# A change to a kernel

A Trainium2 kernel in Tile. Each change is traced through the code before it is run; then its result is given, and at the end why.

## The inputs

From the reference program:

~~~python
D_MODEL = 1024
BATCH = 1
SEQ = 128
DEPTH = 1
DEC_BATCH = 1
DEC_SEQ = 1024
PAST_LEN = 128
GRID_W = 64
MLA_HEADS = 8
Q_LORA = 384
KV_LORA = 256
QK_NOPE = 64
QK_ROPE = 32
V_DIM = 64
QK_SCALE = (QK_NOPE + QK_ROPE) ** -0.5
QBLK = 128
ROPE_BASE = 10000.0
HG_HEADS = 8
HG_DK = 64
HG_DV = 64
CHUNK = 16
D_FF = 2816
EPS = 1e-6
N_MOD = 9
MLA_W = MLA_HEADS * V_DIM
HG_KW = HG_HEADS * HG_DK
HG_W = HG_HEADS * HG_DV
IN_SPLITS = (Q_LORA, KV_LORA, QK_ROPE, HG_KW, HG_KW, HG_KW, HG_W, HG_W, D_MODEL, D_MODEL)
D_IN = Q_LORA + KV_LORA + QK_ROPE + 3 * HG_KW + 2 * HG_W + 2 * D_MODEL
kernel_name = "hybrid_mla_hgrn2_prefix_dit_step"
_drawn_inputs = setup_inputs
def setup_inputs(seed: int = 0) -> dict:
    key = jax.random.key(seed)
    ks = list(jax.random.split(key, 32))
    D = D_MODEL
    def nrm(shape, s=1.0):
        return s * jax.random.normal(ks.pop(), shape, jnp.float32)
    def gain(shape):
        return 1.0 + nrm(shape, 0.1)
    return {
        "x_prompt": nrm((BATCH, SEQ, D)),
        "x_sample": nrm((DEC_BATCH, DEC_SEQ, D)),
        "cache_ckv": nrm((DEC_BATCH, DEPTH, PAST_LEN, KV_LORA)),
        "cache_krope": nrm((DEC_BATCH, DEPTH, PAST_LEN, QK_ROPE)),
        "state_hgrn": nrm((DEC_BATCH, DEPTH, 2, HG_HEADS, HG_DK, HG_DV), 0.5),
        "c": nrm((DEC_BATCH, D)),
        "c_ctx": nrm((D,)),
        "w_ada": nrm((DEPTH, D, N_MOD * D), 0.5 * D ** -0.5),
        "b_ada": nrm((DEPTH, N_MOD * D), 0.01),
        "norm_g": gain((DEPTH, 3, D)),
        "ffn1_w1": nrm((DEPTH, D, D_FF), D ** -0.5),
        "ffn1_w3": nrm((DEPTH, D, D_FF), D ** -0.5),
        "ffn1_w2": nrm((DEPTH, D_FF, D), D_FF ** -0.5),
        "ffn2_w1": nrm((DEPTH, D, D_FF), D ** -0.5),
        "ffn2_w3": nrm((DEPTH, D, D_FF), D ** -0.5),
        "ffn2_w2": nrm((DEPTH, D_FF, D), D_FF ** -0.5),
        "w_in": nrm((DEPTH, D, D_IN), D ** -0.5),
        "q_norm_g": gain((DEPTH, Q_LORA)),
        "w_qb": nrm((DEPTH, Q_LORA, MLA_HEADS * (QK_NOPE + QK_ROPE)), Q_LORA ** -0.5),
        "kv_norm_g": gain((DEPTH, KV_LORA)),
        "w_kvb": nrm((DEPTH, KV_LORA, MLA_HEADS * (QK_NOPE + V_DIM)), KV_LORA ** -0.5),
        "w_up_attn": nrm((DEPTH, MLA_W, D), MLA_W ** -0.5),
        "hg_gamma": nrm((2, DEPTH + 1, HG_KW), 0.5),
        "hg_norm_g": gain((DEPTH, HG_DV)),
        "w_up_rec": nrm((DEPTH, HG_W, D), HG_W ** -0.5),
        "w_out": nrm((DEPTH, D, D), D ** -0.5),
        "final_g": gain((D,)),
    }
def setup_inputs(seed=0):
    import zlib
    import numpy as np
    out = dict(_drawn_inputs(seed))
    spreads = {}
    factors = {'cache_ckv': 8.0,
     'cache_krope': 8.0,
     'state_hgrn': 8.0,
     'b_ada': 2.716,
     'q_norm_g': 8.0,
     'w_qb': 2.747,
     'hg_norm_g': 5.551}
    for name, (base, spread) in spreads.items():
        noise = np.random.default_rng([zlib.crc32(name.encode()), seed]).standard_normal(out[name].shape)
        drawn = base * np.exp(spread * noise) if base else spread * noise
        out[name] = __import__('jax').numpy.asarray(drawn.astype(out[name].dtype))
    for name, factor in factors.items():
        out[name] = (out[name] * factor).astype(out[name].dtype)
    return out
~~~

## The kernel

This version passes the check below. Parts that the changes do not touch are left out, as marked.

~~~python
from contextlib import ExitStack
from functools import partial
from itertools import chain
import concourse.bass as bass
import concourse.tile as tile
from concourse import mybir
from concourse.bass import ts
F32 = mybir.dt.float32
F32R = mybir.dt.float32r
BF16 = mybir.dt.bfloat16
U8 = mybir.dt.uint8
AF = mybir.ActivationFunctionType
# ... lines 13 to 16 left out
P = 128
D = 1024
KT = D // P
TL = 1024
TC = 128
T = TL + TC
# ... lines 23 to 30 left out
H = 8
# ... lines 32 to 35 left out
QW = T // 4
QUARTERS = [(q * QW, (q + 1) * QW) for q in range(4)]
# ... lines 38 to 45 left out
    lo, hi = span(c)
# ... lines 47 to 69 left out
REC = (QUARTERS[1][0], QUARTERS[2][1])
class Trunk:
    def __init__(self, tc, a, o):
        self.tc, self.nc, self.a, self.o = tc, tc.nc, a, o
    def run(self):
        self.part, self.mode, self.chunks, self.bg = {}, "ffn1", ORDER, iter(())
        nc, tc, a = self.nc, self.tc, self.a
        with ExitStack() as st:
            self.cp = st.enter_context(tc.tile_pool(name="cp", bufs=1))
            self.wp = st.enter_context(tc.tile_pool(name="wp", bufs=1))
            self.tp = st.enter_context(tc.tile_pool(name="tp", bufs=27))
            self.dp = st.enter_context(tc.tile_pool(name="dp", bufs=1, space=DRAM))
# ... lines 82 to 96 left out
    def start(self):
# ... lines 98 to 103 left out
        raw = [self.wide("raw0")[:, :D].rearrange("p (k m) -> p k m", k=KT) for _ in range(2)]
# ... lines 105 to 114 left out
        ws = [self.hl(raw[j], [P, KT, P], nc.vector, pin) for j in range(2)]
        for _ in self.ada_pe(1, wada, pin):
# ... lines 117 to 119 left out
        ps = {u: self.bank(("up", "dn")[i // 3], "ps") for i, u in enumerate(units)}
# ... lines 121 to 145 left out
    def tt(self, dt, name):
        return self.tp.tile([P, TW], dt, tag="T", name=name)
# ... lines 148 to 181 left out
    def ffn_pools(self, st):
# ... lines 183 to 185 left out
        self.fp = st.enter_context(tc.tile_pool(name="fp", bufs=1, reuse_waits="tile"))
        self.pp = st.enter_context(tc.tile_pool(name="pp", bufs=1, space=PSUM, reuse_waits="tile"))
    def hl(self, raw, shape, eng=None, pin=lambda i: i, home=None):
        if home == "half":
            wh, wl = [[self.half(n, F32R)[:, : D // 2] for _ in range(2)] for n in ("wxh", "wxl")]
            for v in range(2):
                src = raw[:, 0, ts(v, D // 2)]
                self.nc.scalar.copy(wh[v], src)
                self.nc.gpsimd.tensor_sub(wl[v], src, wh[v])
            return wh, wl
        if home == "pieces":
            wh, wl = [self.wp.tile(shape, F32R, tag=t, bufs=3, name=t) for t in ("wh", "wl")]
            for v in range(2):
                k = slice(4 * v, 4 * v + 4)
                self.nc.scalar.copy(wh[:, k], raw[:, k])
                self.nc.vector.tensor_sub(wl[:, k], raw[:, k], wh[:, k])
            return wh, wl
        if home == "low":
            wh, wl = [self.wp.tile(shape, F32R, tag=t, bufs=3, name=t) for t in ("wh", "wl")]
            self.nc.scalar.copy(wh, raw)
            n = shape[1] // 2
            for v in range(2):
                k = ts(v, n)
                self.nc.vector.tensor_sub(wl[:, k], raw[:, k], wh[:, k])
            return wh, wl
        if home:
            wh, wl = [home(n)[:, :D].rearrange("p (o d) -> p o d", o=1) for n in ("wxh", "wxl")]
        else:
            wh = self.wp.tile(shape, F32R, tag="wh", bufs=3, name="wh")
            wl = self.wp.tile(shape, F32R, tag="wl", bufs=3, name="wl")
        pin(self.nc.scalar.copy(wh, raw))
        pin((eng or self.nc.gpsimd).tensor_sub(wl, raw, wh))
        return wh, wl
    def load_w(self, src, kt, m, pin=lambda i: i, home=None):
        raw = self.wp.tile([P, kt, m], F32, tag="raw", bufs=2, name="raw")
        pin(self.nc.sync.dma_start(raw, src))
        return self.hl(raw, [P, kt, m], None, pin, home)
    def ada_pe(self, m, buf, pin=lambda i: i):
        nc, a = self.nc, self.a
        ps = self.pp.tile([P, 256], F32, tag="ps1", bufs=1, name="adap")
# ... lines 226 to 241 left out
        row = self.fp.tile([P, 256], F32, tag="hf", bufs=self.hfb, name="adar")
# ... lines 243 to 253 left out
    def ada_sum(self, ms, cb, w2, small):
        nc, a = self.nc, self.a
        HD = D // 2
# ... lines 257 to 259 left out
        ws = [w2[:, :HD], w2[:, HD : 2 * HD]]
        units = [(h, i, k) for h in range(2) for i in range(len(ms)) for k in range(KT)]
        def load(n):
            h, i, k = units[n]
            nc.sync.dma_start(ws[n % 2], a["w_aT"][ms[i] - 2, k, :, ts(h, HD)])
        cs = None
        for n, (h, i, k) in enumerate(units):
            if not i and not k:
                cs = [cb() if cb else self.half("cb")[:, :HD] for _ in range(2)]
                row = [self.half("row")[:, :HD] for _ in range(2)] if cb else cs
                for s in range(2):
                    nc.sync.dma_start(row[s], a["cr"][s : s + 1, ts(h, HD)].to_broadcast([P, HD]))
                if not n:
                    load(0)
# ... lines 274 to 276 left out
            if n + 1 < len(units):
                load(n + 1)
            for s in range(2):
                o = acc[:, i, h, k, s : s + 1]
                self.tc.keep_in_program_order(
                    nc.vector.scalar_tensor_tensor(junk, ws[n % 2], 1.0, cs[s], ALU.mult, ALU.mult, accum_out=o)
# ... lines 283 to 304 left out
    def alloc_h(self):
        hl = [(self.tt(F32R, f"xh{k}"), self.tt(F32R, f"xl{k}")) for k in range(KT)]
        self.xh, self.xl = zip(*hl)
    def shift(self):
        for k in range(KT):
            sh = self.modt[:, 0, k, :]
            hi, lo = [t[:, k % 4, QW : QW + 2] for t in self.B[QS[0]][k // 4]]
# ... lines 312 to 315 left out
    def rstd(self, r, ps, w=CW, out=None):
        nc = self.nc
        n = QW if self.mode == "ffn2" else CW
        if w > n:
            t = self.half("rt")[:, :w]
        else:
            t = self.fp.tile([P, n], F32, tag="hf", bufs=self.hfb, name="rt")[:, :w]
        nc.scalar.activation(r, ps, AF.Ln, bias=self.epst)
# ... lines 324 to 327 left out
    def stat(self, c, k):
        nc = self.nc
        lo, hi = span(c)
        cs, n = slice(lo, hi), hi - lo
        sq = self.fp.tile([P, n], F32, tag="hf", bufs=self.hfb, name="sq")
        nc.scalar.activation(sq, self.x[k][:, cs], AF.Square)
        if k == 0:
            self.part[c] = self.bank("up", "acc", n)
# ... lines 336 to 339 left out
    def norm(self, c, i):
        nc = self.nc
        lo, hi = span(c)
        cs = slice(lo, hi)
        rs = self.rs[:, cs]
        if self.mode != "mix":
            rs = self.bank("ps1", "rsp", hi - lo)
# ... lines 347 to 353 left out
        for k in range(KT):
            t = self.fp.tile([P, hi - lo], F32, tag=self.nt[0], bufs=self.nt[1], name="xn")
            if last:
# ... lines 357 to 364 left out
                continue
# ... lines 366 to 379 left out
    def place(self, c):
        q = c[0] // QW
        r = int(q in PAIRS[1])
        return q, r, PAIRS[r].index(q)
    def stat_first(self, c, k, pin):
        nc = self.nc
        cs = slice(c * CW, (c + 1) * CW)
        xv, acc = self.x[k][:, cs], self.rs[:, cs]
        sq = acc if k == 0 else self.fp.tile([P, CW], F32, tag="hf", bufs=self.hfb, name="sq")
# ... lines 389 to 391 left out
    def stat_three(self, pin):
        nc = self.nc
        ps = [self.bank(t, "nps", CW) for t in ("st", "up", "dn")]
# ... lines 395 to 402 left out
        lo, hi = span(c)
        ps = self.pp.tile([P, hi - lo], F32, tag=self.st[0], bufs=self.st[1], name="nps")
        rs = self.rs[:, lo:hi]
        self.nc.tensor.matmul(ps, self.ones, rs, start=True, stop=True)
        self.rstd(rs, ps, hi - lo, out)
    def split(self, q, k, pin):
        nc = self.nc
        for lo, hi, s in segs(QUARTERS[q]):
            g = self.gs[:, 0, k, s : s + 1]
            xv = self.x[k][:, lo:hi]
            hv, lv = [t[:, k % 4, lo - q * QW : hi - q * QW] for t in self.B[q][k // 4]]
            pin(nc.scalar.activation(hv, xv, AF.Identity, scale=g))
            pin(nc.vector.scalar_tensor_tensor(lv, xv, g, hv, ALU.mult, ALU.subtract))
    def mm3(self, ps, terms, start=True, stop=True, pin=lambda i: i):
        nc = self.nc
        n = len(terms)
        for i, (wh, wl, xh, xl) in enumerate(terms):
            pin(nc.tensor.matmul(ps, wh, xh, start=start and i == 0, stop=False))
            pin(nc.tensor.matmul(ps, wh, xl, start=False, stop=False))
            pin(nc.tensor.matmul(ps, wl, xh, start=False, stop=stop and i == n - 1))
    def dense(self, w, c, tag, bufs, m=P):
# ... lines 424 to 429 left out
    def dense_g(self, w, c, tag, bufs, m=P):
        wh, wl = w
        ps = self.pp.tile([m, CW], F32, tag=tag, bufs=bufs, name=tag)
        cs = slice(c * CW, (c + 1) * CW)
        terms = [(wh[:, k], wl[:, k], self.xh[k][:, cs], self.xl[k][:, cs]) for k in range(KT)]
        self.mm3(ps, terms[:4], stop=False)
        yield
        self.mm3(ps, terms[4:], start=False)
        return ps
    def down(self, ws, hs, gm, c, m, tag="dn", bufs=3):
        nc = self.nc
        lo, hi = span(c)
        cs = slice(lo, hi)
        ps = self.pp.tile([P, hi - lo], F32, tag=tag, bufs=bufs, name=tag)
        self.mm3(ps, [(wh, wl, hh[:, cs], hl[:, cs]) for (wh, wl), (hh, hl) in zip(ws, hs)])
# ... lines 445 to 453 left out
    def down_group(self, w2, fs, hs, gm, ws=None):
        ws = ws or [self.load_w(w2[f], 1, D) for f in fs]
        for m in range(KT):
            for c in self.chunks:
                self.down([(rows(wh, m), rows(wl, m)) for wh, wl in ws], hs, gm, c, m)
# ... lines 459 to 461 left out
    def down_last(self, w2, fs, hs, gm, nxt):
# ... lines 463 to 466 left out
        ws = [self.load_w(w2[fs[i]], 1, D, home=spare if i == 3 else None) for i in o]
        hs = [hs[i] for i in o]
        if nxt == 3:
            self.down_final(ws, hs, gm)
# ... lines 471 to 477 left out
        for c in self.chunks:
            cs = slice(*span(c))
            for m in range(KT):
                self.down([(rows(wh, m), rows(wl, m)) for wh, wl in ws], hs, gm, c, m)
# ... lines 482 to 485 left out
            for _ in tail:
                pass
            tail = self.norm(c, nxt)
        self.tail = tail
    def down_final(self, ws, hs, gm):
# ... lines 491 to 493 left out
        for lo, hi in FINAL:
# ... lines 495 to 498 left out
            def terms(m):
                w = [(rows(wh, m), rows(wl, m)) for wh, wl in ws]
                return [(wh, wl, hh[:, lo:hi], hl[:, lo:hi]) for (wh, wl), (hh, hl) in zip(w, hs)]
            if first:
                for m in range(3):
                    early[m] = self.pp.tile([P, n], F32, tag="dn", bufs=3, name="dn")
                    self.mm3(early[m], terms(m)[:3], stop=False, pin=pin)
            for m in range(KT):
                if m in early:
                    ps = early[m]
                    self.mm3(ps, terms(m)[3:], start=False, pin=pin)
                else:
                    ps = self.pp.tile([P, n], F32, tag="dn", bufs=3, name="dn")
                    self.mm3(ps, terms(m)[:2], stop=False, pin=pin)
                    if last and m == 2:
                        next(fin)
                    self.mm3(ps, terms(m)[2:], start=False, pin=pin)
# ... lines 516 to 523 left out
                if last and m > 3:
                    pend.append(sq)
                    if m == 4:
                        stat = self.pp.tile([P, n], F32, tag="up", bufs=3, name="nps")
# ... lines 528 to 530 left out
                if m > 5 and pend:
                    pin(nc.tensor.matmul(stat, self.ones, pend.pop(0), start=False, stop=False))
                if not (last and m == 2):
                    for _ in range(steps[m]):
                        next(fin, None)
            if last:
                for i, sq in enumerate(pend):
# ... lines 538 to 540 left out
                for _ in range(3):
                    next(fin)
                next(own)
                for _ in chain(fin, own):
                    pass
            else:
                fin = self.final(lo, hi, pin)
    def final(self, lo, hi, pin, ps=None):
# ... lines 549 to 553 left out
        pin(nc.scalar.activation(r, ps, AF.Ln, bias=self.epst))
# ... lines 555 to 566 left out
    def mixer_consts(self):
        nc, a, cp = self.nc, self.a, self.cp
        self.mask = cp.tile([P, 4, G], U8, name="mask")
        mf = self.tt(F32, "maskf")[:, : 4 * G]
# ... lines 571 to 575 left out
        nc.vector.memset(self.onesb[64:128, 64:128], 1.0 / 64)
        self.onesq = cp.tile([P, P], F32, name="onesq")
        nc.vector.memset(self.onesq, 1.0 / 384)
        self.onesk = cp.tile([P, P], F32, name="onesk")
        nc.vector.memset(self.onesk, 1.0 / 256)
    def mixer(self):
        nc, tc = self.nc, self.tc
        dram = lambda n, sh: self.dp.tile(sh, F32, name=n)
# ... lines 584 to 590 stand in the diff
            self.st, self.nt, self.hfb = ("sm", 3), ("t", 3), 2
            self.hgrn()
        with ExitStack() as st:
            self.kp = self.fp = st.enter_context(tc.tile_pool(name="kp", bufs=1, reuse_waits="tile"))
            self.pp = st.enter_context(tc.tile_pool(name="pp", bufs=1, space=PSUM, reuse_waits="tile"))
            self.attn()
    def proj(self, w, c, m=P):
        return self.dense(w, c, "mm", self.mmb, m)
    def proj_g(self, w, c):
        return self.dense_g(w, c, "mm", self.mmb)
    def sigm(self, ps):
        s = self.fp.tile([P, CW], F32, tag="sg", bufs=3, name="sg")
        self.nc.scalar.activation(s, ps, AF.Sigmoid)
        return s
    def proj_f(self, i, h, out):
        nc = self.nc
        fs = out["f"] = self.tt(F32, "fs")
        nc.vector.memset(fs[64:P, 0:1], 1.0)
        w = self.load_w(self.a["w_in"][i], KT, P, home="pieces" if h == 0 else "low")
# ... lines 610 to 618 left out
    def proj_q(self, i, out):
        q = out["q"] = self.tt(F32, "q")
        w = self.load_w(self.a["w_in"][i], KT, P, home="pieces" if i == 2 else "low")
# ... lines 622 to 626 left out
    def proj_v(self, i, out):
        nc = self.nc
        V = out["V"] = self.tt(F32, "V")
        w = self.load_w(self.a["w_in"][i], KT, P, home="pieces" if i == 3 else "low")
        for c in ORDER:
# ... lines 632 to 634 left out
            self.later.append(partial(self.turn_v, out, c, t))
            yield
    def turn_v(self, out, c, t):
# ... lines 638 to 640 left out
        self.nc.scalar.copy(out["V"][:, c * CW : (c + 1) * CW], pt)
# ... lines 642 to 649 left out
    def proj_gate(self, i, p, pair):
# ... lines 651 to 653 left out
        w = self.load_w(self.a["w_in"][i], KT, P, home="low")
        sq = self.tt(F32, "osq")[:, :T]
        nc.scalar.activation(sq, oT[:, :T], AF.Square)
        held, normed = [], []
        def norm():
# ... lines 659 to 661 left out
            normed.append(1)
# ... lines 663 to 667 left out
        self.later.append(norm)
        for c in ORDER:
# ... lines 670 to 675 left out
            else:
                held.append(f)
            yield
    def proj_sg(self, j):
        w = self.load_w(self.a["w_in"][20 + j], KT, P, home="low")
        for c in ORDER:
            s = self.sigm((yield from self.proj_g(w, c)))
            self.nc.sync.dma_start(self.sg[j // KT, j % KT][:, c * CW : (c + 1) * CW], s)
            yield
    def hgrn(self):
# ... lines 686 to 696 left out
        heads = [{} for _ in range(H)]
        pairs = [{} for _ in range(4)]
# ... lines 699 to 705 left out
        def scan_of(h):
            p = h // 2
            if h % 2 == 0:
                pairs[p]["o"] = self.tt(F32, "oT")
            d = heads[h]
            d["pair"] = pairs[p]
            d["h"], d["QP"], d["As"] = h, self.tt(F32, "QP"), {}
            d["Gall"] = self.fp.tile([P, 9], F32, tag="Gall", bufs=2, name="Gall")
            return d
        def work_of(h):
            p = h // 2
            work = feed(h + 1) if h + 1 < H else []
            if h and h % 2 == 0:
                work = work + [sgs.pop(), sgs.pop()] + [self.proj_gate(5 * p - 1, p - 1, pairs[p - 1])]
            while len(work) < 4 - (h == 3) + (h == H - 1):
                work.append(sgs.pop())
            return chain(*work)
        pre = iter(())
        for i, _ in enumerate(weave(feed(0))):
# ... lines 725 to 732 left out
            if i == 13:
                for t in self.A1 + [self.A2] + list(self.kr.values()):
                    pin(nc.vector.memset(t, 0.0))
            next(pre, None)
        for _ in pre:
            pass
        self.group()
        work = chain.from_iterable(map(work_of, range(H)))
        old = cur = out = last = None
        for p in range(H * NCH + 1):
# ... lines 743 to 746 left out
            if p + 1 < H * NCH:
                h1, n1 = divmod(p + 1, NCH)
                while min(heads[h1].get("nf", 0), pairs[h1 // 2].get("nq", 0)) <= n1:
                    next(work)
# ... lines 751 to 753 left out
            def slots(k):
                for _ in range(k):
                    next(work, None)
# ... lines 757 to 759 left out
            self.group(old, cur, old, out)
            slots(2 + p % 2)
            self.group(cur, out, old)
            out = None
            if p and n == 0:
                out = self.scan_out(last if h < H else d)
                next(out)
            slots(2)
# ... lines 768 to 778 stand in the diff
        nc = self.nc
        fs, q, QP, hh = d["f"], d["pair"]["q"], d["QP"], d["h"] % 2
        A, B = slice(0, 64), slice(64, P)
        c0 = b * CW
        X, Y = self.XY
        tmp = self.tmp
        fv = fs[:, c0 : c0 + CW].rearrange("p (n e) -> p n e", e=8)
        kk = tmp("kk")
        nc.scalar.activation(kk[A], fs[A, c0 : c0 + CW], AF.Copy, scale=-1.0, bias=1.0)
# ... lines 788 to 792 left out
        for out, pos, off, eng in ((X, (2, 1, 0), 1, nc.vector), (Y, (4, 5, 6, 7), 0, nc.gpsimd)):
            for n, o in enumerate(pos):
# ... lines 795 to 823 left out
    def scan_lev(self, d, b):
# ... lines 825 to 829 left out
        if b == ORDER[0]:
            d["dS"] = self.fp.tile([P, 9, 64], F32, tag="dS", bufs=2, name="dS")
            S = d["S"] = self.fp.tile([P, 8, 64], F32, tag="S", bufs=2, name="S")
# ... lines 833 to 851 left out
        diag = list(zip(diag, diag))
        pair = (A, lv()), (B, lv())
        products(pair, Kb, Qb, diag)
        for dst, mi, (_, ps) in zip((A1, A2), (0, 1), pair):
# ... lines 856 to 863 left out
        for li, m in enumerate((8, 16, 32, 64)):
# ... lines 865 to 876 left out
            for r, eng, t, side, tt in (
# ... lines 878 to 881 left out
            ):
                v = hm(t, m)[r, :, side]
                eng.tensor_tensor(v, v, bc(tt[r], m), ALU.mult)
# ... lines 885 to 889 left out
            if m == 16:
                Ad = tmp("Ad", 2, (P, 3, G))
                nc.vector.tensor_add(Ad, A1, A2)
                for u, _ in diag:
# ... lines 894 to 902 left out
        V = d["pair"]["V"]
        assert d["pair"]["nv"] > ORDER.index(b)
        pd = self.pp.tile([P, 3, 64], F32, tag="sm", bufs=3, name="dS")
        for j in range(3):
            for r in (A, B):
                v = V[:, (3 * b + j) * P + 64 * hh : (3 * b + j) * P + 64 * hh + 64]
                nc.tensor.matmul(pd[r, j], kT[:, j, r], v, start=True, stop=True)
        nc.scalar.copy(dS[:, 3 * b : 3 * b + 3], pd)
    def scan_out(self, d):
        nc = self.nc
        h, V, QP, Gall, S, dS = d["h"], d["pair"]["V"], d["QP"], d["Gall"], d["S"], d["dS"]
# ... lines 914 to 921 left out
        for pairs, lows, highs in (((3, 4), (2, 5)), (2, 4), (4, 6)), (((1, 6), (0, 7), (8,)), (0, 2), (6, 9)):
            po = self.pp.tile([P, 3, P], F32, tag="sm", bufs=3, name="po")
            at = lambda t: po[A, t - lows[0]] if t < lows[1] else po[B, t - highs[0]]
            for pair in pairs:
                for t in pair:
                    w = V[:, t * P + off : t * P + off + 64]
# ... lines 928 to 938 left out
        cs = slice(c * CW, (c + 1) * CW)
        ps = self.pp.tile([P, CW], F32, tag="sm", bufs=3, name="ops")
# ... lines 941 to 943 left out
    def attn(self):
# ... lines 945 to 954 left out
        with tc.tile_pool(name="np", bufs=1, reuse_waits="tile") as self.fp:
            rope = self.tt(F32, "rope")[:, :TL]
# ... lines 957 to 982 left out
            rec, sums = self.rec_half(), self.rec_sums()
            k0, k1, k2 = self.normed(39, 2, self.onesk, self.kg, put_k)
            r0, r1, r2 = self.rope_key(rope, krs, krf, ktc)
            for i, u in enumerate((k0, k1, k0, k2, k1, r0, r1, k2, r2)):
                next(u)
                if i > 3:
                    next(rec)
            prev = iter(())
            qn = [(self.tt(F32R, f"qnh{i}"), self.tt(F32R, f"qnl{i}")) for i in range(3)]
            qu = self.normed(36, 3, self.onesq, self.qg, put_q)
            kv = self.load_kv0()
            for u in qu:
                next(u)
                next(rec, None)
# ... lines 997 to 1000 left out
            KT_ = [(self.tt(F32R, f"kth{i}"), self.tt(F32R, f"ktl{i}")) for i in range(4)]
            for i in range(4):
                for v in range(2):
                    (nc.vector.tensor_copy if (i + v) % 2 else nc.scalar.copy)(KT_[i][v][R1, :T], krs[v][R1])
            next(sums)
            for _ in self.keys(0, ck, ckc, KT_[0:2], ktc[0:2], kv[0], ("mm", 3)):
                next(sums)
            next(prev, None)
        with tc.tile_pool(name="ap", bufs=1, reuse_waits="tile") as self.fp:
            self.heads(qn, ck, ckc, KT_, ktc, rope, kv[1], sums)
# ... lines 1011 to 1022 stand in the diff
        vset = lambda h: Vs[h // 2 % 2]
        def keys(p):
            m = 2 * p % 4
            return self.keys(p, ck, ckc, KT_[m : m + 2], ktc[m : m + 2])
        queries = lambda h: self.queries(h, qn, rope, Q[h % 2], qc)
        values = lambda p: self.values(p, ck, ckc, Vs[p % 2], vc)
        rowmax = lambda h, j: self.rowmax(Q[h % 2], kset(h), j)
        ctx = lambda h: self.head_ctx(h, qc[h], ktc[h % 4], vc[h // 2])
        mm = "mm", 3
        q0, q1 = [self.queries(h, qn, rope, Q[h], qc, mm) for h in range(2)]
        v0 = self.values(0, ck, ckc, Vs[0], vc, w0)
        for _ in weave([v0, q0]):
# ... lines 1035 to 1045 stand in the diff
            p = h // 2
            last = h == H - 1
            odd = h % 2
            more = 2 * p + 2 < H
            side = [
                [] if last or not h else [queries(h + 1)],
                ([(values if odd else keys)(p + 1)] if more else []) + [ctx(h)],
            ]
            for j in range(2):
                rm = rowmax(h, 1) if not j else iter(()) if last else rowmax(h + 1, 0)
                sd = weave(side[j])
                for t, _ in enumerate(self.block(h, j, Q[h % 2], kset(h), vset(h))):
# ... lines 1058 to 1062 left out
                for _ in chain(rm, sd):
                    pass
        for _ in pre:
            pass
        while self.pend:
            self.av()
    def normed(self, i0, n, ones, gain, put):
        nc = self.nc
        ws = [self.load_w(self.a["w_in"][i0 + i], KT, P) for i in range(n)]
        def unit(c):
            tt = self.fp.tile([P, T], F32, tag="nt", bufs=2, name="nt")
            sq = self.fp.tile([P, 2, CW], F32, tag="nsq", bufs=2, name="nsq")
            for i in range(n):
                t = tt[:, ts(i, CW)]
                ps = self.proj(ws[i], c)
# ... lines 1078 to 1086 left out
            for i in range(n):
                t = tt[:, ts(i, CW)]
# ... lines 1089 to 1092 left out
    def rope_key(self, rope, krs, krf, ktc):
        nc = self.nc
        A, R = slice(0, 64), slice(64, 96)
        w = self.load_w(self.a["w_kr"], KT, 64)
        def unit(c):
            t = self.fp.tile([64, CW], F32, tag="krt", bufs=1, name="krt")
            nc.vector.tensor_copy(t, self.proj(w, c, 64))
            for lo, hi, g in segs(c):
                v = t[:, lo - c * CW : hi - c * CW]
                if g:
# ... lines 1103 to 1105 left out
                    continue
                u = self.kp.tile([P, 2, CW], F32, tag="u", bufs=2, name="u")[R, :, : hi - lo]
# ... lines 1108 to 1114 left out
    def rec_half(self):
        nc, (lo, hi) = self.nc, REC
        n = hi - lo
        self.rec = []
        for k in range(4):
            t = self.tt(F32R, "rec")
            self.rec.append((t[:, :n], t[:, n : 2 * n]))
            for v in range(2):
                c = ts(v, QW)
                raw = self.kp.tile([P, QW], F32, tag="gu", bufs=4, name="rraw")
                nc.sync.dma_start(raw, self.orec[k][:, lo + v * QW : lo + (v + 1) * QW])
                nc.scalar.copy(self.rec[k][0][:, c], raw)
# ... lines 1127 to 1148 stand in the diff
        for k in (4, 5, 6, 7, 0, 1, 2):
            th, tl = self.mo[k] = self.tt(F32R, "oh"), self.tt(F32R, "ol")
            src = self.oat[k] if k < 4 else self.orec[k - 4]
            for c in range(NCH):
                cs = slice(c * CW, (c + 1) * CW)
                raw = self.fp.tile([P, CW], F32, tag="vt", bufs=2, name="oraw")
                nc.sync.dma_start(raw, src[:, cs])
                (nc.vector.tensor_copy if k < 3 else nc.scalar.copy)(th[:, cs], raw)
                nc.vector.tensor_sub(tl[:, cs], raw, th[:, cs])
                yield
    def put_oat(self, h, r, cs, ob):
# ... lines 1160 to 1163 left out
        if self.mo[3] is None:
            self.mo[3] = self.tt(F32R, "oh"), self.tt(F32R, "ol")
# ... lines 1166 to 1168 left out
    def load_kv(self, src):
        raw = self.wp.tile([P, 2, P], F32, tag="raw", bufs=2, name="raw")
        self.nc.sync.dma_start(raw, src)
        return raw, *self.hl(raw, [P, 2, P])
    def load_kv0(self):
        nc, a = self.nc, self.a
        kv = "p (v k m) -> p v k m"
        raw = self.wp.tile([P, 512], F32, tag="raw", bufs=2, name="rkv").rearrange(kv, v=2, k=2)
        for v, n in enumerate(("w_kn", "w_v")):
            nc.sync.dma_start(raw[:, v], a[n][0])
        t = self.wp.tile([P, 1024], F32R, tag="raw", bufs=2, name="wkv")
        wh, wl = [t[:, ts(i, 512)].rearrange(kv, v=2, k=2) for i in range(2)]
# ... lines 1181 to 1183 left out
    def values(self, p, ck, ckc, V, vc, w=None, tag=("mx", 2)):
        nc = self.nc
        raw, wh, wl = w or self.load_kv(self.a["w_v"][p])
        Vc = self.fp.tile([P, P], F32, tag="vc", bufs=2, name="vc")
        ps = self.pp.tile([P, P], F32, tag=tag[0], bufs=tag[1], name="vps")
# ... lines 1189 to 1192 left out
        for c in range(NCH):
            cs = slice(c * CW, (c + 1) * CW)
            ps = self.pp.tile([P, CW], F32, tag=tag[0], bufs=tag[1], name="vps")
            self.mm3(ps, [(wh[:, i], wl[:, i], ck[i][0][:, cs], ck[i][1][:, cs]) for i in range(2)])
# ... lines 1197 to 1203 left out
            nc.scalar.copy(V[c][:, :, 0:3:2], pv)
            nc.vector.tensor_sub(V[c][:, :, 3:6:2], pv, V[c][:, :, 0:3:2])
            yield
    def keys(self, p, ck, ckc, KT_, ktc, w=None, tag=("mx", 2)):
        nc = self.nc
        raw, wh, wl = w or self.load_kv(self.a["w_kn"][p])
        A = slice(0, 64)
        for c in range(NCH):
            cs = slice(c * CW, (c + 1) * CW)
            ps = self.pp.tile([P, CW], F32, tag=tag[0], bufs=tag[1], name="kps")
            self.mm3(ps, [(wh[:, i], wl[:, i], ck[i][0][:, cs], ck[i][1][:, cs]) for i in range(2)])
# ... lines 1215 to 1219 left out
        ps = self.pp.tile([P, P], F32, tag=tag[0], bufs=tag[1], name="kps")
# ... lines 1221 to 1225 left out
    def queries(self, h, qn, rope, q, qcs, tag=("mx", 2)):
        nc = self.nc
        A, R = slice(0, 64), slice(64, 96)
        w = self.load_w(self.a["w_qb"][h], 3, P)
# ... lines 1230 to 1233 left out
        def post():
            lo, hi, u = pend.pop(0)
            nc.scalar.copy(qh[R, lo:hi], u)
            nc.gpsimd.tensor_sub(ql[R, lo:hi], u, qh[R, lo:hi])
        for c in ORDER:
            cs = slice(c * CW, (c + 1) * CW)
            ps = self.pp.tile([P, CW], F32, tag=tag[0], bufs=tag[1], name="qps")
            self.mm3(ps, [(w[0][:, i], w[1][:, i], qn[i][0][:, cs], qn[i][1][:, cs]) for i in range(3)])
            for lo, hi, g in segs(c):
                v = slice(lo - c * CW, hi - c * CW)
                if g:
                    nc.scalar.activation(qc, ps[0:96, v], AF.Copy, scale=QKS)
                    continue
                nc.scalar.copy(qh[A, lo:hi], ps[A, v])
                nc.vector.tensor_sub(ql[A, lo:hi], ps[A, v], qh[A, lo:hi])
                u = self.kp.tile([P, 2, CW], F32, tag="u", bufs=2, name="u")[:, :, : hi - lo]
# ... lines 1250 to 1252 left out
                pend.append((lo, hi, u[R, 0]))
# ... lines 1254 to 1275 left out
    def av(self):
        nc = self.nc
        h, j, t, po, V, eh, el = self.pend.pop(0)
        o = h % 2
        v = V[t // 3][:, t % 3].rearrange("p a d -> p (a d)")
        wh, wl = v[:, 64 * o : 64 * o + P], v[:, 192 + 64 * o : 192 + 64 * o + P]
        nc.tensor.matmul(po, wh, eh, start=(t == 0), stop=False)
        nc.tensor.matmul(po, wl, eh, start=False, stop=False)
        nc.tensor.matmul(po, wh, el, start=False, stop=(t == 8))
# ... lines 1285 to 1295 left out
    def block(self, h, j, q, kt, V):
# ... lines 1297 to 1301 left out
        for t in range(9):
# ... lines 1303 to 1314 left out
            self.pend.append((h, j, t, po, V, eh, el))
# ... lines 1316 to 1321 left out
        ps = self.pp.tile([P, P], F32, tag="tr", bufs=1, name="sps")
        nc.tensor.matmul(ps, qc, ktc, start=True, stop=True)
# ... lines 1324 to 1326 left out
        nc.vector.tensor_reduce(nm, ps, AX.X, ALU.max, negate=True)
        nc.scalar.activation(Pt, ps, AF.Exp, bias=nm, accum_out=sums)
# ... lines 1329 to 1340 left out
    def half(self, name, dt=F32):
        return self.fp.tile([P, 2 * QW], dt, tag="xp", bufs=6, name=name)
    def wide(self, name, dt=F32):
        return self.fp.tile([P, T], dt, tag="hh", bufs=8, name=name)
    def slim(self, name):
        return self.fp.tile([P, QW], F32, tag="sl", bufs=4, name=name)
    def bank(self, tag, name, n=QW):
        return self.pp.tile([P, n], F32, tag=tag, bufs=3 if tag in ("up", "dn") else 1, name=name)
    def merge(self):
        nc, a = self.nc, self.a
        hl = self.mo
        self.chunks, self.ticks = QORDER, 0
        self.x = []
        for k in range(KT):
# ... lines 1355 to 1376 stand in the diff
                nc.vector.tensor_add(mt[0], mt[0], mt[1])
                nc.scalar.copy(mh[:, cs], mt[0])
                nc.gpsimd.tensor_sub(ml[:, cs], mt[0], mh[:, cs])
            return mh, ml
        pend = []
        wo = a["w_out"]
        for m in range(KT):
            pend.append((m, up(m)))
# ... lines 1385 to 1391 left out
    def alloc_b(self, l):
        def new(q, n):
            w = QW + (2 if l == 0 and q == QS[0] else 0)
            return self.tt(F32R, n)[:, : 4 * w].rearrange("p (k n) -> p k n", k=4)
        self.B = [[(new(q, "bh"), new(q, "bl")) for _ in range(2)] for q in range(4)]
        self.hd = self.dp.tile([2, 4, P, 4, QW], F32, name=f"hd{l}")
    def whole(self):
        nc = self.nc
        for k in range(KT):
# ... lines 1401 to 1405 left out
            for r in range(2):
                for j, q in enumerate(PAIRS[r]):
                    nc.sync.dma_start(self.hd[r, k % 4][:, 2 * (k // 4) + j], t[:, slice(*QUARTERS[q])])
            yield
    def rewrite(self, q):
# ... lines 1411 to 1413 left out
        for h in (1,) if j else (0, 1):
            for v in range(2):
                t = self.half("hb").rearrange("p (k n) -> p k n", k=2)
                nc.sync.dma_start(t, self.hd[r, 2 * v : 2 * v + 2][:, :, 2 * h + j].rearrange("k p n -> p k n"))
                hi, lo = [w[:, 2 * v : 2 * v + 2, :QW] for w in self.B[q][h]]
                nc.scalar.copy(hi, t)
                nc.vector.tensor_sub(lo, t, hi)
    def sums(self):
        nc = self.nc
        self.X = [{}, {}]
        for r, (q0, q1) in enumerate(PAIRS):
            new = lambda n: self.wide(n, F32R) if r else self.tt(F32R, n)
            X = self.X[r]
            for i in (6, 7, 5, 4):
                X[i] = [new("xo")[:, :T].rearrange("p (k n) -> p k n", k=4) for _ in range(2)]
            X[1], X[2], X[3] = self.B[q0][0], self.B[q0][1], self.B[q1][1]
        steps = [(r, k) for r in range(2) for k in range(4)]
        def load(r, k):
            t = [self.half("hb") for _ in range(2)]
            for v in range(2):
                nc.sync.dma_start(t[v], self.hd[r, k][:, 2 * v : 2 * v + 2].rearrange("p a b -> p (a b)"))
            return t
        t = load(*steps[0])
        yield
        for n, (r, k) in enumerate(steps):
            X = self.X[r]
            B = [v[:, j * QW : (j + 1) * QW] for v in t for j in range(2)]
            s = [self.half("hd") for _ in range(2)]
            S = [v[:, j * QW : (j + 1) * QW] for v in s for j in range(2)]
            if n + 1 < len(steps):
                t = load(*steps[n + 1])
# ... lines 1445 to 1456 left out
    def put(self, t, f, q):
        self.nc.sync.dma_start(self.hs[f][:, q * QW : (q + 1) * QW], t)
    def plain_block(self, l, f, ws, after):
# ... lines 1460 to 1465 left out
        for j, q in order:
            wh, wl = ws[j]
            if early and (j, q) in self.early:
                ps = self.early[j, q]
            else:
                n = QW + (2 if not l and f and q == QS[0] else 0)
                ps = self.bank("up", "ps", n)
                for h in range(2):
                    xh, xl = self.B[q][h]
                    terms = [(wh[:, 4 * h + k], wl[:, 4 * h + k], xh[:, k, :n], xl[:, k, :n]) for k in range(4)]
                    self.mm3(ps, terms, start=h == 0, stop=h == 1)
                    if h == 0:
                        after()
                if n > QW:
                    bias[j] = self.cp.tile([P, 2], F32, tag="bias", bufs=6, name="bias")
                    nc.vector.tensor_copy(bias[j], ps[:, QW:n])
            if early:
                bias[j] = self.bias[j]
            if j == 0:
                s[q] = self.slim("sl")
                if l:
                    nc.scalar.activation(s[q], ps, AF.Silu)
                else:
                    nc.vector.tensor_mul(s[q], ps[:, :QW], self.rs[:, slice(*QUARTERS[q])])
                    for lo, hi, g in segs(QUARTERS[q]):
                        v = s[q][:, lo - q * QW : hi - q * QW]
                        nc.scalar.activation(v, v, AF.Silu, bias=bias[j][:, g : g + 1])
            else:
                if l:
                    nc.vector.tensor_mul(s[q], ps, s[q])
                else:
                    t = self.fp.tile([P, CW], F32, tag="hf", bufs=self.hfb, name="hf")[:, :QW]
                    nc.vector.tensor_mul(t, ps[:, :QW], self.rs[:, slice(*QUARTERS[q])])
                    for lo, hi, g in segs(QUARTERS[q]):
                        v = slice(lo - q * QW, hi - q * QW)
# ... lines 1501 to 1506 left out
    def fast_ops(self, l, fs):
        nc = self.nc
        raws, n = [None, None], 0
        def load(f, i):
            t = raws[i] = self.wp.tile([P, 2, 512], F32, tag="raw", bufs=2, name="raw")
            for v, (j, h) in enumerate((((0, 0), (1, 0)), ((1, 1), (0, 1)))[i]):
                src = self.a["w13"][l, f, j][:, 4 * h : 4 * h + 4].rearrange("p k m -> p (k m)")
                nc.sync.dma_start(t[:, v], src)
        load(fs[0], 0)
        load(fs[0], 1)
        yield
        for j, f in enumerate(fs):
            (a11, a21), (a22, a12) = [(t[:, 0], t[:, 1]) for t in raws]
            s1, s2 = [self.half("ws")[:, :512] for _ in range(2)]
# ... lines 1521 to 1526 left out
            for i in PRODUCTS:
# ... lines 1528 to 1531 left out
                t = self.wp.tile([P, 2, 512], F32R, tag=("wh", "wl")[n % 2], bufs=3, name="wo")
# ... lines 1533 to 1536 left out
                if j + 1 < len(fs) and i in (7, 3):
                    load(fs[j + 1], int(i == 3))
                yield [w.rearrange("p (k m) -> p k m", k=4) for w in (wh, wl)]
    def fast_block(self, f, r):
        nc = self.nc
        blk = self.tt(F32, "et")
        t1, t2, t3, t4 = [blk[:, i * QW : (i + 1) * QW] for i in range(4)]
        X, pr = self.X[r], PAIRS[r]
        tags = {1: "up", 6: ("st", "ps1")[r], 7: "dn", 5: ("up", "dn")[r]}
        banks = {}
        for i in PRODUCTS:
            wh, wl = yield
            home = {2: 1, 4: 7, 3: 5}.get(i, i)
            if home == i:
                banks[i] = self.bank(tags[i], f"b{i}")
            ps = banks[home]
            xh, xl = X[i]
            for k in range(4):
                for v, (w, x) in enumerate(((wh, xh), (wh, xl), (wl, xh))):
                    first = home == i and k == 0 and v == 0
                    last = k == 3 and v == 2
                    nc.tensor.matmul(ps, w[:, k], x[:, k, :QW], start=first, stop=last, skip_group_check=home != i)
# ... lines 1559 to 1568 left out
            elif i == 4:
                nc.vector.tensor_add(t4, ps, t1)
                nc.vector.tensor_mul(t3, t3, t4)
                self.puts.append((t3, f, pr[0]))
            else:
# ... lines 1574 to 1576 left out
                self.puts.append((t1, f, pr[1]))
        yield
    def ffn_fast(self, l, gm, nxt):
# ... lines 1580 to 1586 left out
        for f in range(plain):
            ws = self.pre[f] if l == 0 and f < 2 else [self.load_w(self.a["w13"][l, f, j], KT, P) for j in range(2)]
            if f == 2 - l:
                for _ in steps if l == 0 else self.tail:
                    pass
# ... lines 1592 to 1595 left out
            def after():
# ... lines 1597 to 1603 left out
                if f == plain - 1 and n > 7 and n % 2:
                    made.append(next(ops))
                n += 1
            self.plain_block(l, f, ws, after)
        for _ in sums:
            pass
        made = [w for w in made if w]
        self.B = None
        pend, ws, raws = [], [], []
        ada = self.ada_sum((8,) if l else (2, 3, 4, 5), None, partial(self.tt, F32), self.slim)
        tile = partial(self.tt, F32) if l == 0 else self.wide
        split = partial(self.wide, dt=F32R) if l == 0 else partial(self.tt, F32R)
        spare = partial(self.tt, F32R) if l == 0 else partial(self.wide, dt=F32R)
        def load_x(k):
            t = self.tt(F32, f"x{k}")
# ... lines 1619 to 1624 left out
        def split_h(f, raw):
            new = partial(self.tt, F32R) if f in (16, 17) else split
            hh, hl = new(name="hh")[:, :T], new(name="hl")[:, :T]
            nc.scalar.copy(hh, raw)
            nc.gpsimd.tensor_sub(hl, raw, hh)
            return f, (hh, hl)
        def load_w2(f):
            return self.load_w(w2[f], 1, D, home=spare if f % 2 else None)
        for f in range(plain, NF):
# ... lines 1634 to 1636 left out
            for n in range(7):
                if len(made) < 6:
                    w = next(ops, None)
                    if w:
                        made.append(w)
                w = made.pop(0)
# ... lines 1643 to 1649 left out
                if f == NF - 1:
                    if n == 2:
                        raws = [load_h(0), load_h(1)]
                    elif n == 3:
                        ws.append(load_w2(0))
                        pend.append(split_h(*raws[0]))
                    elif n == 4:
                        pend.append(split_h(*raws[1]))
                    elif n == 5:
                        ws.append(load_w2(1))
# ... lines 1660 to 1664 left out
        if l == 0:
            self.mixer_consts()
            self.bg = self.ada_sum((6, 7), lambda: self.bank("up", "cb", D // 2), partial(self.tt, F32), self.slim)
        for f in range(2, NF):
            pend.append(split_h(*load_h(f)))
            if f % 2 and f < NF - 1:
                fs, hs = zip(*pend[:2])
                self.down_group(w2, fs, hs, gm, ws or [load_w2(v) for v in fs])
                pend, ws = pend[2:], None
        for _ in self.bg:
            pass
        fs, hs = zip(*pend)
        self.down_last(w2, fs, hs, gm, nxt)
def layout(inp):
# ... lines 1679 to 1712 left out
    ws = []
    for p in range(4):
        for h in (2 * p, 2 * p + 1):
            ws += [sl(hff, h, 64), sl(hfb, h, 64)]
        ws += [sl(hq, p, P), sl(hi, p, P), sl(hgt, p, P)]
    a["w_in"] = tiles(np.concatenate(ws + [ga, gr, qc, kvc], 1))
    swap = np.array([8 + i for i in range(8)] + list(range(8)))
# ... lines 1720 to 1727 left out
    a["w_up"] = tiles(np.concatenate([f("w_up_attn")[0], f("w_up_rec")[0]], 0))
# ... lines 1729 to 1786 left out
~~~

## The check

Each version is built for the chip and then run in the instruction-level simulator with its race detector on. The run must end, and the outputs must be finite and agree with the reference within bounds. A version can fail by a data race, a semaphore race, a deadlock, NaN or inf, wrong values, a read of memory that it has not written, or a refusal by the build. The simulator fills memory that was never written with NaN and refuses most reads of bytes that still belong to an earlier tile. Tile gives a tile its slot at its first write; tiles of one tag take their slots in the order in which the code first writes them, while other ready work may be reordered; a deadlock over slots is found when the kernel is built.

## Change 1, to the kernel above

~~~diff
--- before.py
+++ after.py
@@ -584,7 +584,8 @@
         self.sg = dram("sgates", [2, KT, P, T])
         self.orec = dram("orec", [4, P, T])
         self.oat = dram("oat", [4, P, T])
-        self.gated = dram("gated", [KT, P, REC[1] - REC[0]])
+        self.ahead = dram("ahead", [KT, P, REC[1] - REC[0]])
+        self.wrec = dram("wrec", [KT // 2, 2, P, KT * P])
         with ExitStack() as st:
             self.fp = st.enter_context(tc.tile_pool(name="hp", bufs=1, reuse_waits="tile"))
             self.pp = st.enter_context(tc.tile_pool(name="pp", bufs=1, space=PSUM, reuse_waits="tile"))
@@ -768,11 +769,29 @@
             for _ in pre:
                 pass
         self.group(out, out)
-        for _ in work:
-            pass
+        todo = list(range(KT // 2))
+        for i, _ in enumerate(work):
+            if i % 2 == 0 and todo:
+                self.split_up(todo.pop(0))
+        for p in todo:
+            self.split_up(p)
         for n, _ in enumerate(self.proj_gate(19, 3, pairs[3])):
             if n == 0:
                 self.group()
+    def split_up(self, p):
+        nc = self.nc
+        raw = self.wp.tile([P, KT, P], F32, tag="raw", bufs=2, name="raw")
+        for i in range(2):
+            nc.sync.dma_start(raw[:, 4 * i : 4 * i + 4], self.a["w_up"][2 * p + i][:, 4:8])
+        for i, w in enumerate(self.hl(raw, [P, KT, P], home="low")):
+            nc.sync.dma_start(self.wrec[p, i], w.rearrange("p k m -> p (k m)").bitcast(F32))
+    def load_up(self, p):
+        r = []
+        for i, tag in enumerate(("wh", "wl")):
+            w = self.wp.tile([P, KT, P], F32R, tag=tag, bufs=3, name=tag)
+            self.nc.sync.dma_start(w.rearrange("p k m -> p (k m)").bitcast(F32), self.wrec[p, i])
+            r.append(w)
+        return r
     def tmp(self, n, bufs=1, sh=(P, CW)):
         return self.fp.tile(list(sh), F32, tag=n, bufs=bufs, name=n)
     def scan_pre(self, d, b):
@@ -1011,12 +1030,11 @@
     def heads(self, qn, ck, ckc, KT_, ktc, rope, w0, sums):
         nc = self.nc
         Q = [(self.tt(F32R, f"qh{i}"), self.tt(F32R, f"ql{i}")) for i in range(2)]
-        def new_v():
-            v = [self.tt(F32R, "V")[:, :T].rearrange("p (t a d) -> p t a d", t=3, a=6) for _ in range(3)]
+        new_v = lambda: [self.tt(F32R, "V")[:, :T].rearrange("p (t a d) -> p t a d", t=3, a=6) for _ in range(3)]
+        def clear_v(v):
             for t in v:
                 nc.gpsimd.memset(t[:, :, 1].bitcast(F32), 1.0)
                 nc.gpsimd.memset(t[:, :, 4].bitcast(F32), 0.0)
-            return v
         Vs = [new_v()]
         qc, vc = {}, {}
         kset = lambda h: KT_[h % 4]
@@ -1035,11 +1053,13 @@
             next(sums, None)
         for _, ql in Q:
             nc.gpsimd.memset(ql[96:97, :TL].bitcast(F32), 0.0)
+        clear_v(Vs[0])
         for _ in weave([rowmax(0, 0), q1]):
             next(sums, None)
         for _ in sums:
             pass
         Vs.append(new_v())
+        clear_v(Vs[1])
         self.pend, self.mo = [], [None] * 8
         pre = self.preload()
         for h in range(H):
@@ -1127,22 +1147,22 @@
                 nc.vector.tensor_sub(self.rec[k][1][:, c], raw, self.rec[k][0][:, c])
                 yield
     def rec_sums(self):
-        nc, lo = self.nc, REC[0]
-        load = lambda m: self.load_w(self.a["w_up"][m][:, 4:8], 4, P, home="low")
-        ws = [load(0), load(1)]
+        nc = self.nc
+        ws = [self.load_up(0)]
         yield
         for m in range(KT):
-            wh, wl = ws.pop(0)
-            if m + 2 < KT:
-                ws.append(load(m + 2))
+            if m % 2 == 0:
+                wh, wl = ws.pop()
+                if m + 2 < KT:
+                    ws.append(self.load_up(m // 2 + 1))
             for v in range(2):
                 c = ts(v, QW)
-                g = self.kp.tile([P, QW], F32, tag="gu", bufs=4, name="eg")
-                nc.sync.dma_start(g, self.sg[1, m][:, lo + v * QW : lo + (v + 1) * QW])
                 ps = self.pp.tile([P, QW], F32, tag="av", bufs=2, name="ues")
-                self.mm3(ps, [(wh[:, k], wl[:, k], self.rec[k][0][:, c], self.rec[k][1][:, c]) for k in range(4)])
-                nc.vector.tensor_mul(g, ps, g)
-                nc.sync.dma_start(self.gated[m][:, c], g)
+                w = lambda t, k: t[:, 4 * (m % 2) + k]
+                self.mm3(ps, [(w(wh, k), w(wl, k), self.rec[k][0][:, c], self.rec[k][1][:, c]) for k in range(4)])
+                u = self.kp.tile([P, QW], F32, tag="gu", bufs=4, name="eu")
+                nc.scalar.copy(u, ps)
+                nc.sync.dma_start(self.ahead[m][:, c], u)
                 yield
     def preload(self):
         nc = self.nc
@@ -1355,22 +1375,26 @@
             t = self.tt(F32, f"x{k}")
             nc.sync.dma_start(t[:, :T], self.xs[k])
             self.x.append(t)
+        rw = []
         def up(m):
             mh, ml = self.wide("mh", F32R), self.wide("ml", F32R)
-            wh, wl = self.load_w(a["w_up"][m], KT, P)
+            wh, wl = self.load_w(a["w_up"][m][:, :4], 4, P)
+            if m % 2 == 0:
+                rw.append(self.load_up(m // 2))
+            rh, rl = [t[:, 4 * (m % 2) : 4 * (m % 2) + 4] for t in rw[m // 2]]
             for c in QORDER:
                 cs = slice(*c)
                 mt = []
                 for i in (1, 0):
-                    if i and REC[0] <= c[0] < REC[1]:
-                        t = self.fp.tile([P, QW], F32, tag="hf", bufs=3, name="mt")
-                        nc.sync.dma_start(t, self.gated[m][:, c[0] - REC[0] : c[1] - REC[0]])
-                        mt.append(t)
-                        continue
                     g = self.slim("g")
                     nc.sync.dma_start(g, self.sg[i, m][:, cs])
-                    ps = self.bank("up", "ups")
-                    self.mm3(ps, [(wh[:, k], wl[:, k], hl[k][0][:, cs], hl[k][1][:, cs]) for k in range(4 * i, 4 * i + 4)])
+                    if i and REC[0] <= c[0] < REC[1]:
+                        ps = self.fp.tile([P, QW], F32, tag="hf", bufs=3, name="mu")
+                        nc.sync.dma_start(ps, self.ahead[m][:, c[0] - REC[0] : c[1] - REC[0]])
+                    else:
+                        ps = self.bank("up", "ups")
+                        w = (rh, rl) if i else (wh, wl)
+                        self.mm3(ps, [(w[0][:, k], w[1][:, k], *[t[:, cs] for t in hl[4 * i + k]]) for k in range(4)])
                     t = self.fp.tile([P, QW], F32, tag="hf", bufs=3, name="mt")
                     nc.vector.tensor_mul(t, ps, g)
                     mt.append(t)
~~~

### Trace

**1. Hunks in order.**
- `mixer`: DRAM `gated` becomes `ahead` (same shape, [8, P, 576]). New DRAM tile `wrec` is [4, 2, P, 1024].
- `hgrn` tail: `split_up(p)` is called on even steps of `work`. It uses wp tags `raw` (2), `wh` and `wl` (3 each) and writes `wrec`. `load_up` reads `wrec` into `wh`/`wl`.
- `heads`: the memsets of V leave `new_v` for `clear_v`, called after `weave([v0, q0])` for `Vs[0]` and at once for `Vs[1]`.
- `rec_sums`: weights come from `load_up`, two m per tile. PSUM `av` is copied to kp `gu` and sent to `ahead`, with no gate.
- `merge`: `load_w` covers k 0..3 only, `rw` holds the `load_up` tiles, `g` is always loaded, and `mu` (tag `hf`) reads `ahead`.

**2. `wrec` contents.** For p=0, i=0, `raw[:, 0:4]` receives `w_up[0][:, 4:8]`. For i=1, `raw[:, 4:8]` receives `w_up[1][:, 4:8]`. For p=3 the sources are m=6 and m=7. `hl(..., home="low")` writes the whole of `wh`, then `wl` in two halves with n=4, and returns `(wh, wl)`. Each is flattened to [P, 1024], which matches `wrec[p, i]`. Is every p written? `for p in todo: self.split_up(p)` handles any not met during `work`, so all four are. Both sides are tiles, so the DRAM write-to-read dependence is tracked as `gated`'s was.

**3. Legality of the DMAs.** A DMA to a float32r destination would be a cast, and the Trainium skill allows a cast only from GpSimd. Both DMAs use `.bitcast(F32)` on the SBUF side and `wrec` is F32, so no cast arises on the sync queue. The bits stored are already the rounded high part and the float32r low part, and they come back unchanged. Might a float32r matmul be refused because a plain F32 instruction wrote its operand? The V tiles are written through `bitcast(F32)` by memset, and `av` reads those same columns as float32r (`v[:, 64*o : 64*o+P]` includes a=1). That form builds, though by memset and not by DMA; a small doubt remains.

**4. `split_up` and slots in hgrn.** Each call takes one raw, one wh and one wl. Their readers are copy, subtract and the two output DMAs, none of which wait for later work. `work` is a chain, so one projection's weight pair is held beside it: two of three slots. No cycle.

**5. `rec_sums` by hand.** The first `next` loads up0 and yields. At m=0, `ws.pop()` gives up0 and up1 is loaded. m=1 keeps up0 with offset 4. At m=2 up1 is popped and up2 loaded. At m=6 up3 is popped and 8<8 is false. Index `4 * (m % 2) + k` gives 0..3 for even m and 4..7 for odd m, as written by `split_up`. Yields number 1+16 as before, so the bare `next(sums)` calls keep their supply. `scalar.copy(u, ps)` reads PSUM and writes SBUF, which is legal.

**6. wh/wl slots here.** Two up tiles plus one query weight fill three slots. If the order is up0, up1, up2, q0, then q0's weight takes up0's slot, whose last reader is m=1, earlier in program order. q1 is loaded only after q0 has run out. Raw is now free of this stream, which matters because `load_kv0` takes both raw slots. The q0 weight waits for v0, and up3 may wait behind q0's first write. This closes if v0 itself waits on neither; see step 7.

**7. T slots with the memset moved.** V slots are now taken at the `values` writes, interleaved with Q0's first writes. Could V1 sit behind Q0, Q0 wait for `rec` to be freed by sums, sums wait for up3, up3 for q0's weight, and that for v0? This needs T to be short. Count without ck: rope 1, qn 6, KT_ 8, rec 4, V 3, Q 4 give 26 of 27. Is ck (four tiles) in T as well? Its allocation is left out. After sums the passing code holds rope 1 + qn 6 + KT_ 8 + Q 4 + two V sets 6 = 25, and ck is still read by `values(1)`. With ck in T that would be 29, and later queries, keys and values need all of them, so the passing code could not build. ck is therefore elsewhere, 26 fit, and the cycle never closes. `put_oat`'s pair is unchanged.

**8. Are V columns written before they are read, and never overwritten?** `values` writes a = 0, 2 and 3, 5; `clear_v` writes a = 1 and 4. These are disjoint, so the order does not matter. Outside `values`, V's reader is `av`, fed by `block`, after both `clear_v` calls. `rowmax(0, 0)` takes Q and the keys, not V. `vset(0)` is `Vs[0]`, cleared before the h loop. `Vs[1]` is also cleared before it.

**9. `merge` arithmetic.** REC is (288, 864). Quarters 1 and 2 read `ahead[m]` at 0:288 and 288:576, where `rec_sums` stored v=0 and v=1. Then `tensor_mul(t, ps, g)` applies gate `sg[1, m]`, the product the old code stored in `gated`. Outside REC, i=1 uses `(rh, rl)` with `hl[4 + k]`, and i=0 uses `(wh, wl)` with `hl[k]`. The old pairing was the same. `rw[m // 2]` exists because the append happens at even m: m=1 reads rw[0], m=7 reads rw[3].

**10. `merge` slots.** hf, three slots: mu, mt (i=1) and mt (i=0) are the most one chunk needs, and mu is released by its multiply. sl, four slots: two g per chunk, each released by its multiply. wh/wl: w_up(m) plus the rec pair is two during `up`. The rec pair lives from even m to odd m. The `wo` loads are in the omitted lines 1385 to 1391. Two of them beside a live rec pair make three, which fits; three beside it would not. The printed lines do not decide this.

**11. Removed names.** `gated` is replaced at its write and its read. `lo` is no longer used in `rec_sums`. New SBUF tiles reuse existing tags at no larger size (`wh` 4 KiB, as `load_w` with KT, P), so space does not grow.

**12. Weighing.** No printed line shows a failure. The riskiest new access is the float32r matmul on tiles that a DMA filled from `wrec`. The matching index `4 * (m % 2) + k` covers its contents, and the F32 bitcasts avoid a cast on the sync queue. The remaining doubts are the hidden `wo` loads competing for wh slots, and the operand check of step 3. The forecast is that the version will pass.

Verdict before the run: it passes the check (chance of passing: 82 in 100).

### Result

The version passed the check.

## Why change 1 passed

A near version produced NaN or inf:

~~~text
NonfiniteError: wrec_9018 has 131072 nan elements, 100%
~~~

From that version to this one:

~~~diff
--- before.py
+++ after.py
@@ -770,7 +770,10 @@
                 pass
         self.group(out, out)
+        todo = list(range(KT // 2))
         for i, _ in enumerate(work):
-            if i % 3 == 0 and i < 12:
-                self.split_up(i // 3)
+            if i % 2 == 0 and todo:
+                self.split_up(todo.pop(0))
+        for p in todo:
+            self.split_up(p)
         for n, _ in enumerate(self.proj_gate(19, 3, pairs[3])):
             if n == 0:
@@ -1387,5 +1390,5 @@
                     nc.sync.dma_start(g, self.sg[i, m][:, cs])
                     if i and REC[0] <= c[0] < REC[1]:
-                        ps = self.slim("u")
+                        ps = self.fp.tile([P, QW], F32, tag="hf", bufs=3, name="mu")
                         nc.sync.dma_start(ps, self.ahead[m][:, c[0] - REC[0] : c[1] - REC[0]])
                     else:
~~~

`split_up(p)` must run for p = 0 to 3, because `load_up(p)` reads both halves of each `wrec[p, i]`. The steps left in `work` at that point are not a printed number, so calls tied to step numbers can be lost.

The near version called `self.split_up(i // 3)` only under `i % 3 == 0 and i < 12`, that is at i = 0, 3, 6 and 9, with nothing after the loop. If `work` yields fewer than ten more steps, p = 3 is never written. Its message reports 131072 elements, 100% NaN. That is 128 × 1024, exactly one `wrec[p, i]`, the slice `load_up` reads. The message does not name the slice.

The passing version draws p from `todo` on even steps and then runs `for p in todo: self.split_up(p)`, so all four are written however short `work` is. The deciding rule comes from the message and the check: DRAM never written reads as NaN. The `slim` to `hf` hunk concerns slots and cannot leave `wrec` unwritten.

The other halves of the transfer agree in the code: `w_up[2 * p + i][:, 4:8]` fills `raw[:, 4 * i : 4 * i + 4]`, and the readers index `4 * (m % 2) + k`.

The trace in hindsight. The forecast was right. Step 2 decided it: it asked whether every p is written and closed that with `for p in todo: self.split_up(p)`, the line the near version lacked. Step 12 nevertheless named the float32r operand filled by DMA as the riskiest access. The recounts hold: 1 + 16 yields, 26 T tiles before the sums end, 25 after, 29 with ck. Step 7 inferred that ck lies outside T, since its allocation is left out, and step 10 left the `wo` loads open. The pass settles for the build and simulator that the F32 bitcast DMA into a float32r tile is accepted and that the slots suffice; it settles nothing about the chip.

To carry over. When writes to a DRAM scratch tile are spread over the steps of a generator of unprinted length, check that a loop after it issues whatever writes remain before the first read.
